# A change to a kernel

A Trainium2 kernel in raw Bass. Each change is traced through the code before it is run; then its result is given, and at the end why.

## The inputs

From the reference program:

~~~python
D_MODEL = 1024
BATCH = 1
SEQ = 256
DEPTH = 2
ATTN_WIDTH = D_MODEL // 2
HEAD_DIM = 64
N_ATTN_HEADS = ATTN_WIDTH // HEAD_DIM
DILATED_PATTERNS = ((128, 1), (512, 4), (2048, 16))
REL_BUCKETS = 32
REL_MAX_DISTANCE = 1024
SSM_WIDTH = D_MODEL - ATTN_WIDTH
SSM_GROUP = 16
SSM_GROUPS = SSM_WIDTH // SSM_GROUP
SSM_STATE = 64
STEP_MIN = 1e-3
STEP_MAX = 1e-1
PEER_HEADS = 8
PEER_KEYS = 128
PEER_EXPERTS = PEER_KEYS * PEER_KEYS
PEER_QUERY_DIM = 128
PEER_TOPK = 16
PEER_CHUNK = 128
EPS = 1e-6
NEG_INF = -1e30
kernel_name = "hybrid_dilated_attn_s5_peer_encoder"
_drawn_inputs = setup_inputs
def setup_inputs(seed: int = 0) -> dict:
    key = jax.random.key(seed)
    ks = jax.random.split(key, 24)
    f32 = jnp.float32
    def nrm(k, shape, scale):
        return jax.random.normal(k, shape, f32) * scale
    mix_in = 3 * ATTN_WIDTH + SSM_WIDTH
    ssm_shape = (DEPTH, 2, SSM_GROUPS, SSM_STATE)
    return {
        "x": nrm(ks[0], (BATCH, SEQ, D_MODEL), 1.0),
        "w_in": nrm(ks[1], (DEPTH, D_MODEL, mix_in), D_MODEL ** -0.5),
        "w_out": nrm(ks[2], (DEPTH, D_MODEL, D_MODEL), D_MODEL ** -0.5),
        "rel_bias": nrm(ks[3], (REL_BUCKETS, N_ATTN_HEADS), 0.5),
        "g_attn": 1.0 + nrm(ks[4], (DEPTH, ATTN_WIDTH), 0.05),
        "g_ssm": 1.0 + nrm(ks[5], (DEPTH, SSM_WIDTH), 0.05),
        "norm_mix": 1.0 + nrm(ks[6], (DEPTH, D_MODEL), 0.05),
        "norm_ffn": 1.0 + nrm(ks[7], (DEPTH, D_MODEL), 0.05),
        "lam_re": -0.5 + nrm(ks[8], ssm_shape, 0.01),
        "lam_im": math.pi * jnp.arange(SSM_STATE, dtype=f32) + nrm(ks[9], ssm_shape, 0.01),
        "log_step": jax.random.uniform(ks[10], (DEPTH, 2, SSM_GROUPS), f32,
                                       minval=math.log(STEP_MIN), maxval=math.log(STEP_MAX)),
        "b_re": nrm(ks[11], (DEPTH, 2, SSM_GROUPS, SSM_STATE, SSM_GROUP), (2 * SSM_GROUP) ** -0.5),
        "b_im": nrm(ks[12], (DEPTH, 2, SSM_GROUPS, SSM_STATE, SSM_GROUP), (2 * SSM_GROUP) ** -0.5),
        "c_re": nrm(ks[13], (DEPTH, 2, SSM_GROUPS, SSM_GROUP, SSM_STATE), (2 * SSM_STATE) ** -0.5),
        "c_im": nrm(ks[14], (DEPTH, 2, SSM_GROUPS, SSM_GROUP, SSM_STATE), (2 * SSM_STATE) ** -0.5),
        "d_skip": nrm(ks[15], (DEPTH, SSM_WIDTH), 1.0),
        "w_glu": nrm(ks[16], (DEPTH, SSM_WIDTH, 2 * SSM_WIDTH), SSM_WIDTH ** -0.5),
        "w_query": nrm(ks[17], (DEPTH, D_MODEL, PEER_HEADS * PEER_QUERY_DIM), D_MODEL ** -0.5),
        "sub_keys": nrm(ks[18], (DEPTH, 2, PEER_HEADS, PEER_KEYS, PEER_QUERY_DIM // 2),
                         (PEER_QUERY_DIM // 2) ** -0.5),
        "expert_u": nrm(ks[19], (DEPTH, PEER_EXPERTS, D_MODEL), D_MODEL ** -0.5),
        "expert_v": nrm(ks[20], (DEPTH, PEER_EXPERTS, D_MODEL), PEER_HEADS ** -0.5),
        "norm_final": 1.0 + nrm(ks[21], (D_MODEL,), 0.05),
    }
def setup_inputs(seed=0):
    import zlib
    import numpy as np
    out = dict(_drawn_inputs(seed))
    spreads = {}
    factors = {}
    for name, (base, spread) in spreads.items():
        noise = np.random.default_rng([zlib.crc32(name.encode()), seed]).standard_normal(out[name].shape)
        drawn = base * np.exp(spread * noise) if base else spread * noise
        out[name] = __import__('jax').numpy.asarray(drawn.astype(out[name].dtype))
    for name, factor in factors.items():
        out[name] = (out[name] * factor).astype(out[name].dtype)
    return out
~~~

## The kernel

This version passes the check below. Parts that the changes do not touch are left out, as marked.

~~~python
import concourse.bass as bass
from concourse import mybir
from contextlib import ExitStack
F32 = mybir.dt.float32
F32R = mybir.dt.float32r
U32 = mybir.dt.uint32
ALU = mybir.AluOpType
ACT = mybir.ActivationFunctionType
AX = mybir.AxisListType
P = 128
D = 1024
S = 256
DEPTH = 2
AW = 512
# ... lines 15 to 17 left out
DC = D // P
TT = S // P
NT = 8
PH = 8
PK = 128
TOPK = 16
# ... lines 24 to 28 left out
INV_TWO_PI = 0.15915494309189535
TWO_PI_BELOW = 6.28318501
HALF_PI = 1.5707963267948966
# ... lines 32 to 37 stand in the diff
    with ctx:
        def sb(name, shape, dt=F32):
            return ctx.enter_context(nc.sbuf_tensor(name, shape, dt))
        def sem(name):
            return ctx.enter_context(nc.semaphore(name))
        cst = sb("cst", [P, NCONST])
        ident, antiident, iota = cst[:, 0:P], cst[:, P:2 * P], cst[:, 2 * P:3 * P]
        steps_ab = cst[:, 3 * P:3 * P + 32]
        iota16 = cst[:, 2 * P:2 * P + TOPK]
        gain = sb("gain", [P, 28])
# ... lines 48 to 56 stand in the diff
        w_hl = [sb(f"w_hl{i}", [P, 2, S], F32R) for i in range(2)]
# ... lines 58 to 63 stand in the diff
        def take(words):
            at[0] += words
            assert at[0] <= PK * S
            return arena[:, at[0] - words:at[0]]
        xs_f = take(TT * D)
        xs = xs_f.rearrange("p (a n) -> p a n", a=TT)
# ... lines 70 to 82 stand in the diff
        tab = take(2 * NT * S).rearrange("p (s n t) -> p s n t", s=2, n=NT)
        turn_f = take(2 * 2 * S)
        turn = turn_f.rearrange("p (s r t) -> p s r t", s=2, r=2)
        turn2 = take(2 * 2 * S).rearrange("p (s r t) -> p s r t", s=2, r=2)
        drive = take(2 * 2 * S).rearrange("p (s r t) -> p s r t", s=2, r=2)
        state = take(2 * 2 * S).rearrange("p (s r t) -> p s r t", s=2, r=2)
        outc = take(2 * 2 * S).rearrange("p (s r t) -> p s r t", s=2, r=2)
        outs = take(2 * 2 * S).rearrange("p (s r t) -> p s r t", s=2, r=2)
        w_out_sb = arena[:, big:big + DC * D].rearrange("p (k n) -> p k n", k=DC)
        xn = arena[:, big:big + TT * D].rearrange("p (a n) -> p a n", a=TT)
        b_f = take(NT * 2 * P)
        b_sb = b_f.rearrange("p (n r m) -> p n r m", n=NT, r=2)
        mixT = b_f.rearrange("p (k t) -> p k t", k=DC)
        c_raw = take(NT * 2 * 32).rearrange("p (n r m) -> p n r m", n=NT, r=2)
        c_sb = take(3 * NT * 32).rearrange("p (j n m) -> p j n m", j=3, n=NT)
        probs_f = take(4 * S)
        probs = probs_f.rearrange("p (s t) -> p s t", s=4)
# ... lines 100 to 106 stand in the diff
        par = take(3 * 32).rearrange("p (k n) -> p k n", k=3)
        sm = take(24 * 32).rearrange("p (k n) -> p k n", k=24)
        stat = take(32)
        sel0 = at[0]
        wq_slot = bias_f[:, 0:2048].rearrange("p (s k n) -> p s k n", s=2, k=DC)
        key_slot = bias_f[:, 2048:2048 + 2 * P].rearrange("p (s n) -> p s n", s=2)
        at[0] = big
        def again(words):
            return take(words)
        qh = again(S)
        sc = again(2 * TT * PK).rearrange("p (b a n) -> p b a n", b=2, a=TT)
        sc2 = again(2 * TT * PK).rearrange("p (b a n) -> p b a n", b=2, a=TT)
# ... lines 119 to 128 left out
        sel = again(3 * TT * PH * TOPK).rearrange("p (k a h j) -> p k a h j", k=3, a=TT, h=PH)
# ... lines 130 to 136 left out
        ps = ctx.enter_context(nc.psum_tensor("ps", [P, 8, 512], F32))
# ... lines 138 to 150 left out
        s_layer = sem("s_layer")
# ... lines 152 to 155 left out
        s_hT = sem("s_hT")
# ... lines 157 to 162 left out
        s_proj = sem("s_proj")
# ... lines 164 to 167 left out
        s_c = sem("s_c")
        s_bu = sem("s_bu")
        s_pp = sem("s_pp")
        s_drive = sem("s_drive")
        s_state = sem("s_state")
        s_outs = sem("s_outs")
        s_outc = sem("s_outc")
        s_y = sem("s_y")
        s_ysum = sem("s_ysum")
        s_yT = sem("s_yT")
# ... lines 178 to 180 left out
        s_ptr = sem("s_ptr")
        s_pT = sem("s_pT")
        s_pv = sem("s_pv")
        s_attn = sem("s_attn")
# ... lines 185 to 194 left out
        s_spill = sem("s_spill")
        s_wq = [sem(f"s_wq{i}") for i in range(2)]
        s_q = sem("s_q")
        s_qh = sem("s_qh")
        s_sc = sem("s_sc")
        s_sc_sb = sem("s_sc_sb")
        s_sc_used = sem("s_sc_used")
        s_topd = sem("s_topd")
        s_gexp = sem("s_gexp")
        s_sel = sem("s_sel")
        s_seltr = sem("s_seltr")
        s_selT = sem("s_selT")
        s_hhi = sem("s_hhi")
# ... lines 208 to 214 stand in the diff
        s_u_hi = sem("s_u_hi")
        s_v_hi = sem("s_v_hi")
        s_u_lo = sem("s_u_lo")
        s_v_lo = sem("s_v_lo")
        s_u_mm = sem("s_u_mm")
        s_v_mm = sem("s_v_mm")
        s_gelu = sem("s_gelu")
        s_wt = sem("s_wt")
# ... lines 223 to 227 left out
        def col(ap, i, n=1):
            return ap[:, bass.ds(i, n)]
# ... lines 230 to 232 left out
        def _(sp):
# ... lines 234 to 241 left out
            overlap = bass.AP(toep_d, 0, [[1, P], [TOEP, NH], [1, 3 * P]])
            def load_u(l, c, s):
                sp.dma_start(u_raw[s][:, :, :], expert_u[bass.ds(l * PK + c, 1), :, :]
                             .rearrange("o p n -> (o p) n").rearrange("p (k n) -> p k n", k=DC)).then_inc(s_u_ld[s], 16)
            def load_v(l, c, s):
                sp.dma_start(v_raw[s][:, :], expert_v[bass.ds(l * PK + c, 1), :, :]
                             .rearrange("o p n -> (o p) n")).then_inc(s_v_ld[s], 16)
            with sp.Fori(0, DEPTH) as l:
                sp.wait_ge(s_layer, 1 + l)
                sp.dma_start(gain[:, :], gains[bass.ds(l, 1), :, :].rearrange("o p n -> (o p) n"))\
                    .then_inc(s_gain, 16)
                sp.dma_start(par, ssm_par[bass.ds(l, 1), :, :, :].rearrange("o p k n -> (o p) k n"))\
                    .then_inc(s_par, 16)
# ... lines 255 to 261 stand in the diff
                    sp.dma_start(w_slot_f, w_in[bass.ds(it, 1), :, :].rearrange("o p n -> (o p) n"))\
                        .then_inc(s_w, 16)
                    sp.wait_ge(s_bu, 1 + it * NT)
                    sp.dma_start(b_f, ssm_b[bass.ds(it, 1), :, :].rearrange("o p n -> (o p) n"))\
                        .then_inc(s_bc, 16)
                    sp.wait_ge(s_c, 1 + it)
                    sp.dma_start(c_raw, ssm_c[bass.ds(it, 1), :, :].rearrange("o p n -> (o p) n")
                                 .rearrange("p (n r m) -> p n r m", n=NT, r=2)).then_inc(s_bc, 16)
                sp.wait_ge(s_proj, 1 + (l + 1) * 3 * NQ)
                sp.dma_start(w_glu_sb, w_glu[bass.ds(l, 1), :, :].rearrange("o p n -> (o p) n")
                             .rearrange("p (k n) -> p k n", k=4)).then_inc(s_wglu, 16)
                sp.wait_ge(s_y, 1 + (l + 1) * NT * NQ)
                sp.dma_start(w_out_sb, w_out[bass.ds(l, 1), :, :].rearrange("o p n -> (o p) n")
# ... lines 275 to 297 stand in the diff
            sp.dma_start(gfin, norm_final.partition_broadcast(P)).then_inc(s_gfin, 16)
            sp.wait_ge(s_fin, 1)
            sp.dma_start(out.rearrange("(a p) n -> p a n", p=P), xn).then_inc(s_out, 16)
            sp.wait_ge(s_out, 16)
        @block.tensor
        def _(pe):
# ... lines 304 to 306 left out
            def transposes(src, sem_done):
                for c in range(DC):
# ... lines 309 to 313 left out
            with pe.Fori(0, DEPTH) as l:
# ... lines 315 to 317 left out
                with pe.Fori(0, NQ) as q:
                    it = l * NQ + q
                    pe.wait_ge(s_hT, (2 * l + 1) * DC)
                    pe.wait_ge(s_bias, 16 * (l + 1))
                    pe.wait_ge(s_w, 16 * (it + 1))
                    pe.wait_ge(s_attn, 1 + it)
                    pe.wait_ge(s_pT, 1 + it * 2)
                    for kind, bank, o in ((3, 4, 0), (0, 0, 0), (1, 0, S)):
# ... lines 326 to 328 left out
                        if kind != 0:
                            m.then_inc(s_proj, 1)
# ... lines 331 to 334 left out
                    m.then_inc(s_proj, 1)
                    def b_product(n):
                        if n < 2:
                            pe.wait_ge(s_pp, 1 + it * NT)
                        else:
                            pe.wait_ge(s_pp, 1 + it * NT + n - 1)
# ... lines 341 to 343 left out
                        m.then_inc(s_bu, 1)
                    def c_product(n):
                        pe.wait_ge(s_outc, 1 + it * NT + n + 1)
# ... lines 347 to 353 left out
                        m.then_inc(s_y, 1)
# ... lines 355 to 362 left out
                    def prob_transposes(head):
# ... lines 364 to 369 left out
                        m.then_inc(s_ptr, 1)
                    def values(head):
                        pe.wait_ge(s_pT, 1 + it * 2 + head + 1)
# ... lines 373 to 385 left out
                    pe.wait_ge(s_ysum, 1 + it)
                    pe.wait_ge(s_c, 1 + it + 1)
# ... lines 388 to 398 left out
                pe.wait_ge(s_yT, 1 + NQ * (l + 1))
                pe.wait_ge(s_attn, 1 + NQ * (l + 1))
# ... lines 401 to 408 left out
                transposes(mixn, s_mixtr)
                pe.wait_ge(s_mixT, (l + 1) * DC)
                pe.wait_ge(s_wout, 16 * (l + 1))
                for a in range(TT):
                    for half in range(2):
                        for k in range(DC):
                            m = pe.matmul(ps[:, 4 + 2 * a + half, :], mixT[:, k, a * P:(a + 1) * P],
                                          w_out_sb[:, k, half * 512:(half + 1) * 512],
                                          start=(k == 0), stop=(k == DC - 1))
# ... lines 418 to 460 stand in the diff
                            m = pe.matmul(ps[:, 4 + s, 0:S], u_hl[s][:, wp, k, :], h_hl[:, hp_, k, :],
                                          start=(k == 0 and j == 0), stop=(k == DC - 1 and j == 2))
                    m.then_inc(s_u_mm, 1)
                def down(c, s, first=False, last=False):
                    n = l * PK + c
                    pe.wait_ge(s_v_lo, n + 1)
                    pe.wait_ge(s_wt, n + 1)
                    terms = ((0, 0), (0, 1), (1, 0))
                    for a in range(TT):
                        for j, (wp, vp) in enumerate(terms):
                            for half in range(2):
                                m = pe.matmul(ps[:, 2 * a + half, :], w_hl[s][:, wp, a * P:(a + 1) * P],
# ... lines 473 to 488 stand in the diff
            def fenced():
                act.activation(fence[0:1, 0:1], fence[0:1, 1:2], ACT.Copy)
            act.wait_ge(s_toep_mm, 1)
            act.activation(toep_sb, ps[0:NH, 0, :], ACT.Copy).then_inc(s_toep_sb, 1)
# ... lines 493 to 495 left out
            with act.Fori(0, DEPTH) as l:
                act.wait_ge(s_xin, 16)
                act.wait_ge(s_layer, 1 + l)
# ... lines 499 to 514 left out
                for c in range(DC):
                    act.wait_ge(s_tr, l * DC + c // 2 + 1)
                    act.activation(hT[:, c, :], ps[:, c // 2, (c % 2) * S:(c % 2 + 1) * S], ACT.Copy,
                                   scale=g_mix[:, c:c + 1]).then_inc(s_hT, 1)
                with act.Fori(0, NQ) as q:
# ... lines 520 to 526 left out
                    act.wait_ge(s_proj, 1 + it * 3 + 1)
                    act.wait_ge(s_ysum, 1 + it)
                    act.activation(uT, ps[:, 4, 0:S], ACT.Copy).then_inc(s_u_sb, 1)
                    act.activation(uTr, ps[:, 4, 0:S][:, ::-1], ACT.Copy).then_inc(s_u_sb, 1)
                    act.wait_ge(s_proj, 1 + it * 3 + 2)
                    act.activation(qT, ps[:, 0, 0:S], ACT.Copy, scale=HD ** -0.5).then_inc(s_qkv_sb, 1)
                    act.activation(kT, ps[:, 0, S:2 * S], ACT.Copy).then_inc(s_qkv_sb, 1)
                    act.wait_ge(s_proj, 1 + it * 3 + 3)
# ... lines 535 to 543 left out
                    for head in range(2):
                        act.wait_ge(s_ptr, 1 + it * 2 + head + 1)
                        act.activation(pT, ps[:, 4, :].rearrange("p (s a n) -> p s a n", s=2, a=TT), ACT.Copy)\
                            .then_inc(s_pT, 1)
                    act.drain()
                    act.wait_ge(s_ysum, 1 + it + 1)
                    fenced()
                    act.activation(yT[:, bass.ds(q, 1), :].rearrange("p o n -> p (o n)"), ysum[:, 1, :],
                                   ACT.Gelu).then_inc(s_yT, 1)
# ... lines 553 to 555 left out
                act.wait_ge(s_attn, 1 + NQ * (l + 1))
# ... lines 557 to 565 left out
                for c in range(DC):
                    act.wait_ge(s_mixtr, l * (DC // 2) + c // 2 + 1)
                    act.activation(mixT[:, c, :], ps[:, c // 2, (c % 2) * S:(c % 2 + 1) * S], ACT.Copy,
# ... lines 569 to 576 left out
                for c in range(DC):
                    act.wait_ge(s_tr, l * DC + DC // 2 + c // 2 + 1)
                    act.activation(hT[:, c, :], ps[:, c // 2, (c % 2) * S:(c % 2 + 1) * S], ACT.Copy,
# ... lines 580 to 635 stand in the diff
                if a:
                    act.drain()
                squares(xs[:, a, :], D, a, turn_f)
            act.drain()
            act.activation(stat[:, 2:4], stat[:, 0:2], ACT.Sqrt, bias=eps_c, scale=1.0 / D).then_inc(s_rms, 1)
        @block.vector
        def _(dve):
            dve.memset(rel_sb, 1.0).then_inc(s_relones, 1)
# ... lines 644 to 652 stand in the diff
            with dve.Fori(0, DEPTH) as l:
                dve.wait_ge(s_rms, 3 * l + 1)
                dve.reciprocal(stat[:, 4:6], stat[:, 2:4])
# ... lines 656 to 723 left out
                with dve.Fori(0, NQ) as q:
# ... lines 725 to 728 left out
                    dve.wait_ge(s_outc, 1 + it * NT)
                    dve.wait_ge(s_tr, l * DC + DC // 2)
# ... lines 731 to 734 left out
                    tt(tab[:, 0, :, :], tab[:, 0, :, :], tab[:, 1, :, :], ALU.subtract).then_inc(s_turns, 1)
# ... lines 736 to 738 left out
                    def turn_in(n):
                        s = n % 2
                        dve.wait_ge(s_bu, 1 + it * NT + n + 1)
                        if n < 2:
                            dve.wait_ge(s_drive, 1 + it * NT)
                        else:
                            dve.wait_ge(s_drive, 1 + it * NT + n - 1)
                        src = ps[:, 5 + s, :].rearrange("p (r t) -> p r t", r=2)
                        tt(turn[:, s, :, :], src, two(1, n), ALU.mult)
                        tt(turn2[:, s, :, :], src, two(0, n), ALU.mult).then_inc(s_pp, 1)
                    def scan(n):
                        s = n % 2
                        dve.wait_ge(s_drive, 1 + it * NT + n + 1)
                        if n < 2:
                            dve.wait_ge(s_y, 1 + it * NT)
                        else:
                            dve.wait_ge(s_y, 1 + it * NT + n - 1)
                        r_all = col(mag, q * NT + n).broadcast_to([P, S])
                        for r in range(2):
                            dve.tensor_tensor_scan(state[:, s, r, :], r_all, drive[:, s, r, :], 0.0,
                                                   ALU.mult, ALU.add).then_inc(s_state, 1)
                        dve.wait_ge(s_state, 1 + 2 * (it * NT + n + 1))
# ... lines 761 to 766 left out
                    def attn_out():
# ... lines 768 to 774 left out
                        m.then_inc(s_attn, 1)
# ... lines 776 to 784 left out
                    dve.wait_ge(s_y, 1 + (it + 1) * NT)
                    dve.scalar_tensor_tensor(ysum[:, 0, :], uT, col(d_skip, q), ps[:, 7, 0:S], ALU.mult, ALU.add)
                    dve.drain()
                    dve.wait_ge(s_yT, 1 + it)
                    tt(ysum[:, 1, :], ysum[:, 0, :], ps[:, 7, S:2 * S][:, ::-1], ALU.add).then_inc(s_ysum, 1)
# ... lines 790 to 799 left out
                for a in range(TT):
                    for half in range(2):
                        dve.wait_ge(s_wo, 4 * l + 2 * a + half + 1)
# ... lines 803 to 812 left out
                tt(h_hl[:, 1, :, :], hT, h_hl[:, 0, :, :].bitcast(F32), ALU.subtract).then_inc(s_hlo, 1)
# ... lines 814 to 824 left out
                    for a, b, v, i in zip(src, spare, vals, idx):
                        m = dve.max_index(i[:, 8:16], v[:, 8:16], b)
                    return m
# ... lines 828 to 834 stand in the diff
                        .then_inc(s_sc_used, 1)
                    dve.drain()
                    dve.tensor_copy(i16, i16u)
# ... lines 838 to 851 left out
                    for b in range(2):
                        for a in range(TT):
                            tt(pick[:, b, a, :, :], rank[:, b, a, :].unsqueeze(2).broadcast_to([P, 16, 16]),
                               over(iota16, 16), ALU.is_equal)
# ... lines 856 to 858 left out
                            tt(pick[:, b, a, :, :], pick[:, b, a, :, :], over(i16[:, b, a, :], 16), ALU.mult)
                    dve.drain()
                    for b in range(2):
# ... lines 862 to 868 stand in the diff
                dve.reciprocal(gsum, gsum)
# ... lines 870 to 917 stand in the diff
                        o = xs[:, a, half * 512:(half + 1) * 512]
                        m = tt(o, o, ps[:, 2 * a + half, :], ALU.add)
                m.then_inc(s_layer, 1)
# ... lines 921 to 927 left out
            m.then_inc(s_fin, 1)
        @block.gpsimd
# ... lines 930 to 935 stand in the diff
                    def f(i):
                        return sm[:, i, bass.ds(q * NT, NT)].unsqueeze(2).broadcast_to([P, NT, 32])
# ... lines 938 to 940 left out
                    pool.wait_ge(s_ptr, 1 + it * 2)
# ... lines 942 to 946 left out
                    pool.wait_ge(s_y, 1 + it * NT)
                    tt(c_sb[:, 0, :, :], c_tmp[:, 0, :, :], c_tmp[:, 1, :, :], ALU.subtract)
                    tt(c_sb[:, 1, :, :], c_tmp[:, 1, :, :], c_tmp[:, 0, :, :], ALU.subtract)
                    tt(c_sb[:, 2, :, :], c_tmp[:, 2, :, :], c_tmp[:, 3, :, :], ALU.add).then_inc(s_c, 1)
                    def drives(n):
                        s = n % 2
                        pool.wait_ge(s_pp, 1 + it * NT + n + 1)
                        if n < 2:
                            pool.wait_ge(s_state, 1 + 2 * it * NT)
                        else:
                            pool.wait_ge(s_state, 1 + 2 * (it * NT + n - 1))
                        tt(drive[:, s, 0, :], turn[:, s, 0, :], turn2[:, s, 1, :], ALU.add)
                        tt(drive[:, s, 1, :], turn[:, s, 1, :], turn2[:, s, 0, :], ALU.subtract)\
                            .then_inc(s_drive, 1)
                    drives(0)
                    for n in range(NT):
                        if n + 1 < NT:
                            drives(n + 1)
                        pool.wait_ge(s_state, 1 + 2 * (it * NT + n + 1))
                        if n < 2:
                            pool.wait_ge(s_y, 1 + it * NT)
                        else:
# ... lines 969 to 974 stand in the diff
    import concourse.bacc as bacc
    from concourse.bass_utils import run_bass_kernel_spmd
# ... lines 977 to 982 left out
    a_w_in = lay(w_in, (L, DC, P, 4, NQ, P), (0, 4, 2, 1, 3, 5), (L * NQ, P, DC * 512))
    a_w_out = lay(w_out, (L, DC, P, D), (0, 2, 1, 3), (L, P, DC * D))
    a_w_glu = lay(w_glu, (L, 4, P, D), (0, 2, 1, 3), (L, P, 4 * D))
    a_w_query = lay(w_query, (L, DC, P, PH, P), (0, 3, 2, 1, 4), (L * PH, P, DC * P))
# ... lines 987 to 1036 left out
~~~

## The check

Each version is built for the chip and then run in the instruction-level simulator with its race detector on. The run must end, and the outputs must be finite and agree with the reference within bounds. A version can fail by a data race, a semaphore race, a deadlock, NaN or inf, wrong values, a read of memory that it has not written, or a refusal by the build. The simulator fills memory that was never written with NaN and refuses most reads of bytes that still belong to an earlier tile.

## Change 1, to the kernel above

~~~diff
--- before.py
+++ after.py
@@ -32,6 +32,8 @@
 LOWEST = -3.0e38
 NCONST = 3 * P + 32
 TOEP = 2 * S
+EARLY = 32
+HOT = 8
 def encoder(nc, x, w_in, w_out, w_glu, w_query, keys, expert_u, expert_v, rel_bias, gains,
             norm_final, ssm_par, ssm_b, ssm_c, consts, bucket_rows, out):
     ctx = ExitStack()
@@ -48,9 +50,8 @@
         g_mix, g_ffn, g_cat, d_skip = gain[:, 0:8], gain[:, 8:16], gain[:, 16:24], gain[:, 24:28]
         tiny = sb("tiny", [P, 4])
         eps_c, half_pi_c = tiny[:, 0:1], tiny[:, 1:2]
-        fence = sb("fence", [P, 2])
+        fence = sb("fence", [P, 3])
         sel_T = sb("sel_T", [P, 3, S])
-        hot = sb("hot", [P, 4, 2, P])
         h_hl = sb("h_hl", [P, 2, DC, S], F32R)
         u_hl = [sb(f"u_hl{i}", [P, 2, DC, P], F32R) for i in range(2)]
         v_hl = [sb(f"v_hl{i}", [P, 2, D], F32R) for i in range(2)]
@@ -58,6 +59,8 @@
         u_raw = [sb(f"u_raw{i}", [P, DC, P]) for i in range(2)]
         v_raw = [sb(f"v_raw{i}", [P, D]) for i in range(2)]
         act_w = sb("act_w", [P, 2, S])
+        hot1 = v_raw[0][:, :].rearrange("p (j n) -> p j n", j=HOT)
+        hot2 = v_raw[1][:, :].rearrange("p (j n) -> p j n", j=HOT)
         arena = sb("arena", [P, PK * S])
         gates = arena[:, :].rearrange("p (c t) -> p c t", t=S)
         at = [0]
@@ -70,13 +73,15 @@
         w_slot_f = take(DC * 512)
         w_slot = w_slot_f.rearrange("p (k m n) -> p k m n", k=DC, m=4)
         w_glu_sb = w_slot_f.rearrange("p (k n) -> p k n", k=4)
-        hT_f = take(DC * S)
-        hT = hT_f.rearrange("p (k t) -> p k t", k=DC)
-        mixn = hT_f.rearrange("p (a n) -> p a n", a=TT)
         slots = take(4 * S)
         uT, uTr, qT, kT = (slots[:, i * S:(i + 1) * S] for i in range(4))
         ssm = slots.rearrange("p (a n) -> p a n", a=TT)
         v_sb = take(TT * P).rearrange("p (a n) -> p a n", a=TT)
+        attn = take(TT * AW).rearrange("p (a n) -> p a n", a=TT)
+        assert at[0] >= EARLY * S
+        hT_f = take(DC * S)
+        hT = hT_f.rearrange("p (k t) -> p k t", k=DC)
+        mixn = hT_f.rearrange("p (a n) -> p a n", a=TT)
         bias_f = take(NH * 3 * P)
         bias = bias_f.rearrange("p (h n) -> p h n", h=NH)
         big = at[0]
@@ -100,7 +105,6 @@
         c_tmp = probs_f.rearrange("p (j n m) -> p j n m", j=4, n=NT)
         angle_t = probs_f.rearrange("p (n j) -> p n j", j=32)
         pT = take(2 * S).rearrange("p (s a t) -> p s a t", s=2, a=TT)
-        attn = take(TT * AW).rearrange("p (a n) -> p a n", a=TT)
         yT = take(4 * S).rearrange("p (k t) -> p k t", k=4)
         ysum = take(2 * S).rearrange("p (s t) -> p s t", s=2)
         angle = take(NQ * NT * 32).rearrange("p (n j) -> p n j", j=32)
@@ -208,7 +212,7 @@
         s_hlo = sem("s_hlo")
         s_hot = sem("s_hot")
         s_hot_free = sem("s_hot_free")
-        s_gmm = sem("s_gmm")
+        s_gmul = sem("s_gmul")
         s_gates = sem("s_gates")
         s_u_ld = [sem(f"s_u_ld{i}") for i in range(2)]
         s_v_ld = [sem(f"s_v_ld{i}") for i in range(2)]
@@ -255,7 +259,6 @@
                 sp.dma_start(bias, overlap).then_inc(s_bias, 16)
                 for s in range(2):
                     load_u(l, s, s)
-                    load_v(l, s, s)
                 with sp.Fori(0, NQ) as q:
                     it = l * NQ + q
                     sp.wait_ge(s_proj, 1 + it * 3)
@@ -275,23 +278,39 @@
                              .rearrange("p (k n) -> p k n", k=DC)).then_inc(s_wout, 16)
                 sp.wait_ge(s_x1, l + 1)
                 sp.dma_start(x_d.ap(), xs_f).then_inc(s_spill, 16)
-                with sp.Fori(0, PH // 2) as hp:
+                def load_head(h, s):
+                    ih = l * PH + h
+                    sp.dma_start(wq_slot[:, s, :, :], w_query[bass.ds(ih, 1), :, :]
+                                 .rearrange("o p n -> (o p) n").rearrange("p (k n) -> p k n", k=DC))\
+                        .then_inc(s_wq[s], 16)
+                    sp.dma_start(key_slot[:, s, :], keys[bass.ds(ih, 1), :, :]
+                                 .rearrange("o p n -> (o p) n")).then_inc(s_wq[s], 16)
+                def next_u(c, s):
+                    sp.wait_ge(s_u_lo, l * PK + c - 1)
+                    load_u(l, c, s)
+                def next_v(c, s):
+                    sp.wait_ge(s_v_lo, l * PK + c - 1)
+                    load_v(l, c, s)
+                for s in range(2):
+                    load_head(s, s)
+                with sp.Fori(0, PH // 2 - 1) as hp:
                     for s in range(2):
-                        ih = l * PH + hp * 2 + s
-                        if s == 0:
-                            sp.wait_ge(s_sc, 1 + ih)
-                        sp.dma_start(wq_slot[:, s, :, :], w_query[bass.ds(ih, 1), :, :]
-                                     .rearrange("o p n -> (o p) n").rearrange("p (k n) -> p k n", k=DC))\
-                            .then_inc(s_wq[s], 16)
-                        sp.dma_start(key_slot[:, s, :], keys[bass.ds(ih, 1), :, :]
-                                     .rearrange("o p n -> (o p) n")).then_inc(s_wq[s], 16)
-                with sp.Fori(0, PK // 2 - 1) as i:
+                        for j in range(4):
+                            next_u(hp * 8 + s * 4 + j + 2, j % 2)
+                        sp.wait_ge(s_sc, 1 + l * PH + hp * 2 + s + 1)
+                        load_head(hp * 2 + s + 2, s)
+                for j in range(8):
+                    next_u(EARLY - 8 + j + 2, j % 2)
+                sp.wait_ge(s_gates, 4 + (l + 1) * (S // 4))
+                for s in range(2):
+                    load_v(l, s, s)
+                with sp.Fori(0, EARLY // 2) as i:
                     for s in range(2):
-                        n = l * PK + i * 2 + s + 1
-                        sp.wait_ge(s_u_lo, n)
-                        load_u(l, i * 2 + s + 2, s)
-                        sp.wait_ge(s_v_lo, n)
-                        load_v(l, i * 2 + s + 2, s)
+                        next_v(i * 2 + s + 2, s)
+                with sp.Fori(0, (PK - EARLY) // 2 - 1) as i:
+                    for s in range(2):
+                        next_u(i * 2 + s + EARLY + 2, s)
+                        next_v(i * 2 + s + EARLY + 2, s)
                 sp.wait_ge(s_wt, (l + 1) * PK)
                 sp.dma_start(xs_f, x_d.ap()).then_inc(s_xback, 16)
             sp.wait_ge(s_layer, 1 + DEPTH)
@@ -418,43 +437,10 @@
                         m.then_inc(s_wo, 1)
                 pe.wait_ge(s_xn, 2 * l + 2)
                 transposes(xn, s_tr)
-                with pe.Fori(0, PH // 2) as hp:
-                    for s in range(2):
-                        ih = l * PH + hp * 2 + s
-                        if s == 0:
-                            pe.wait_ge(s_hT, (2 * l + 2) * DC)
-                        pe.wait_ge(s_wq[s], 32 * (l * (PH // 2) + hp + 1))
-                        for k in range(DC):
-                            m = pe.matmul(ps[:, 4 + s, 0:S], wq_slot[:, s, k, :], hT[:, k, :],
-                                          start=(k == 0), stop=(k == DC - 1))
-                        m.then_inc(s_q, 1)
-                        pe.wait_ge(s_qh, ih + 1)
-                        pe.wait_ge(s_sc_sb, 1 + ih)
-                        for half in range(2):
-                            for a in range(TT):
-                                m = pe.matmul(ps[:, half, a * PK:(a + 1) * PK],
-                                              qh[half * 64:half * 64 + 64, a * P:(a + 1) * P],
-                                              key_slot[half * 64:half * 64 + 64, s, :], start=True, stop=True)
-                        m.then_inc(s_sc, 1)
-                pe.wait_ge(s_sel, l + 1)
-                for k in range(3):
-                    for a in range(TT):
-                        m = pe.transpose(ps[:, 2 + k // 2, (k % 2) * S + a * P:(k % 2) * S + (a + 1) * P],
-                                         sel[:, k, a, :, :].rearrange("p h j -> p (h j)"), ident)
-                m.then_inc(s_seltr, 1)
-                with pe.Fori(0, S // 8) as i:
-                    for j in range(8):
-                        tok = l * S + i * 8 + j
-                        if j % 4 == 0:
-                            pe.wait_ge(s_gates, (l * (S // 8) + i) * 2 + j // 4 + 1)
-                        pe.wait_ge(s_hot, tok + 1)
-                        m = pe.matmul(ps[:, 6 + j // 4, (j % 4) * P:(j % 4 + 1) * P], hot[:, j % 4, 1, :],
-                                      hot[:, j % 4, 0, :], start=True, stop=True)
-                        m.then_inc(s_hot_free, 1)
                 def up(c, s):
                     n = l * PK + c
                     pe.wait_ge(s_u_lo, n + 1)
-                    pe.wait_ge(s_gelu, 1 + (l * PK if isinstance(c, int) else n - 1))
+                    pe.wait_ge(s_gelu, 2 + n - 1)
                     terms = ((0, 0), (0, 1), (1, 0))
                     for k in range(DC):
                         for j, (wp, hp_) in enumerate(terms):
@@ -473,16 +459,58 @@
                                               v_hl[s][:, vp, half * 512:(half + 1) * 512],
                                               start=(first and j == 0), stop=(last and j == 2))
                     m.then_inc(s_v_mm, 1)
-                pe.wait_ge(s_hlo, l + 1)
-                pe.wait_ge(s_selT, l + 1)
-                up(0, 0)
-                up(1, 1)
+                with pe.Fori(0, PH // 2) as hp:
+                    for s in range(2):
+                        ih = l * PH + hp * 2 + s
+                        if s == 0:
+                            pe.wait_ge(s_hT, (2 * l + 2) * DC)
+                        pe.wait_ge(s_wq[s], 32 * (l * (PH // 2) + hp + 1))
+                        for k in range(DC):
+                            m = pe.matmul(ps[:, 6, 0:S], wq_slot[:, s, k, :], hT[:, k, :],
+                                          start=(k == 0), stop=(k == DC - 1))
+                        m.then_inc(s_q, 1)
+                        pe.wait_ge(s_hlo, l + 1)
+                        for j in range(2):
+                            up(hp * 8 + s * 4 + j, j)
+                        pe.wait_ge(s_qh, ih + 1)
+                        pe.wait_ge(s_sc_sb, 1 + ih)
+                        for half in range(2):
+                            for a in range(TT):
+                                m = pe.matmul(ps[:, half, a * PK:(a + 1) * PK],
+                                              qh[half * 64:half * 64 + 64, a * P:(a + 1) * P],
+                                              key_slot[half * 64:half * 64 + 64, s, :], start=True, stop=True)
+                        m.then_inc(s_sc, 1)
+                        for j in range(2):
+                            up(hp * 8 + s * 4 + j + 2, j)
+                pe.wait_ge(s_sel, l + 1)
+                for k in range(3):
+                    for a in range(TT):
+                        m = pe.transpose(ps[:, 2 + k // 2, (k % 2) * S + a * P:(k % 2) * S + (a + 1) * P],
+                                         sel[:, k, a, :, :].rearrange("p h j -> p (h j)"), ident)
+                m.then_inc(s_seltr, 1)
+                with pe.Fori(0, S // 16) as i:
+                    pe.wait_ge(s_selT, l + 1)
+                    for j in range(16):
+                        tok = l * S + i * 16 + j
+                        if j % 4 == 0:
+                            pe.wait_ge(s_gates, (l * (S // 16) + i) * 4 + j // 4 + 1)
+                        pe.wait_ge(s_hot, tok + 1)
+                        m = pe.matmul(ps[:, j // 4, (j % 4) * P:(j % 4 + 1) * P], hot2[:, j % HOT, :],
+                                      hot1[:, j % HOT, :], start=True, stop=True)
+                        m.then_inc(s_hot_free, 1)
                 down(0, 0, first=True)
-                with pe.Fori(0, PK // 2 - 1) as i:
-                    up(i * 2 + 2, 0)
-                    down(i * 2 + 1, 1)
-                    up(i * 2 + 3, 1)
-                    down(i * 2 + 2, 0)
+                down(1, 1)
+                with pe.Fori(0, EARLY // 2 - 1) as i:
+                    for s in range(2):
+                        down(i * 2 + s + 2, s)
+                up(EARLY, 0)
+                with pe.Fori(0, (PK - EARLY) // 2 - 1) as i:
+                    up(i * 2 + EARLY + 1, 1)
+                    down(i * 2 + EARLY, 0)
+                    up(i * 2 + EARLY + 2, 0)
+                    down(i * 2 + EARLY + 1, 1)
+                up(PK - 1, 1)
+                down(PK - 2, 0)
                 down(PK - 1, 1, last=True)
         @block.scalar
         def _(act):
@@ -580,56 +608,73 @@
                                    scale=g_ffn[:, c:c + 1]).then_inc(s_hT, 1)
                 act.drain()
                 act.activation(h_hl[:, 0, :, :], hT, ACT.Copy).then_inc(s_hhi, 1)
+                def high_u(c, s, pair):
+                    act.wait_ge(s_u_ld[s], 16 * (l * (PK // 2) + pair + 1))
+                    act.wait_ge(s_u_mm, 2 + l * PK + c - 1)
+                    act.activation(u_hl[s][:, 0, :, :], u_raw[s][:, :, :], ACT.Copy).then_inc(s_u_hi, 1)
+                def high_v(c, s, pair):
+                    act.wait_ge(s_v_ld[s], 16 * (l * (PK // 2) + pair + 1))
+                    act.wait_ge(s_v_mm, 2 + l * PK + c - 1)
+                    act.activation(v_hl[s][:, 0, :], v_raw[s][:, :], ACT.Copy).then_inc(s_v_hi, 1)
+                def gelu_early(c, s):
+                    act.drain()
+                    act.wait_ge(s_u_mm, 2 + l * PK + c + 1)
+                    fenced()
+                    act.activation(gates[:, bass.ds(c, 1), :].rearrange("p o t -> p (o t)"), ps[:, 4 + s, 0:S],
+                                   ACT.Gelu).then_inc(s_gelu, 1)
+                def gelu(c, s):
+                    n = l * PK + c
+                    act.wait_ge(s_u_mm, 2 + n + 1)
+                    act.wait_ge(s_wt, n - 1)
+                    act.activation(act_w[:, s, :], ps[:, 4 + s, 0:S], ACT.Gelu).then_inc(s_gelu, 1)
+                high_u(0, 0, 0)
+                high_u(1, 1, 0)
                 with act.Fori(0, PH // 2) as hp:
                     for s in range(2):
                         ih = l * PH + hp * 2 + s
+                        if s == 0:
+                            act.wait_ge(s_spill, 16 * (l + 1))
                         act.wait_ge(s_q, ih + 1)
-                        act.activation(qh, ps[:, 4 + s, 0:S], ACT.Copy).then_inc(s_qh, 1)
+                        act.activation(qh, ps[:, 6, 0:S], ACT.Copy).then_inc(s_qh, 1)
+                        for j in range(2):
+                            c = hp * 8 + s * 4 + j
+                            gelu_early(c, j)
+                            high_u(c + 2, j, hp * 4 + s * 2 + 1)
                         act.wait_ge(s_sc, 1 + ih + 1)
                         act.wait_ge(s_sc_used, 1 + ih)
                         act.activation(sc, ps[:, 0:2, 0:S].rearrange("p b (a n) -> p b a n", a=TT), ACT.Copy)\
                             .then_inc(s_sc_sb, 1)
+                        for j in range(2):
+                            c = hp * 8 + s * 4 + j + 2
+                            gelu_early(c, j)
+                            high_u(c + 2, j, hp * 4 + s * 2 + 2)
                 act.wait_ge(s_topd, l + 1)
                 act.activation(sel[:, 2, :, :, :], sel[:, 2, :, :, :], ACT.Exp).then_inc(s_gexp, 1)
                 act.wait_ge(s_seltr, l + 1)
                 act.activation(sel_T[:, 0:2, :], ps[:, 2, :].rearrange("p (k t) -> p k t", k=2), ACT.Copy)
                 act.activation(sel_T[:, 2, :], ps[:, 3, 0:S], ACT.Copy).then_inc(s_selT, 1)
-                act.wait_ge(s_spill, 16 * (l + 1))
-                with act.Fori(0, S // 8) as i:
-                    for j in range(2):
+                with act.Fori(0, S // 16) as i:
+                    for j in range(4):
                         act.drain()
-                        act.wait_ge(s_hot_free, 4 + l * S + i * 8 + 4 * j + 4)
+                        act.wait_ge(s_gmul, (l * (S // 16) + i) * 4 + j + 1)
                         fenced()
-                        act.activation(gates[:, :, bass.ds(i * 8 + j * 4, 4)],
-                                       ps[:, 6 + j, :].rearrange("p (t c) -> p c t", c=PK), ACT.Copy)\
-                            .then_inc(s_gates, 1)
-                def split_high(c, pair, s):
-                    n = l * PK + c
-                    act.wait_ge(s_u_ld[s], 16 * (l * (PK // 2) + pair + 1))
-                    if not (isinstance(c, int) and c < 2):
-                        act.wait_ge(s_u_mm, n - 1)
-                    act.activation(u_hl[s][:, 0, :, :], u_raw[s][:, :, :], ACT.Copy).then_inc(s_u_hi, 1)
-                    act.wait_ge(s_v_ld[s], 16 * (l * (PK // 2) + pair + 1))
-                    if not (isinstance(c, int) and c < 2):
-                        act.wait_ge(s_v_mm, 1 + n - 1)
-                    act.activation(v_hl[s][:, 0, :], v_raw[s][:, :], ACT.Copy).then_inc(s_v_hi, 1)
-                def gelu(c, s):
-                    n = l * PK + c
-                    act.wait_ge(s_u_mm, n + 1)
-                    if not (isinstance(c, int) and c < 2):
-                        act.wait_ge(s_wt, n - 1)
-                    act.activation(act_w[:, s, :], ps[:, 4 + s, 0:S], ACT.Gelu).then_inc(s_gelu, 1)
-                act.wait_ge(s_v_mm, 1 + l * PK)
-                split_high(0, 0, 0)
-                split_high(1, 0, 1)
-                for s in range(2):
-                    gelu(s, s)
-                    split_high(s + 2, 1, s)
-                with act.Fori(0, PK // 2 - 2) as i:
+                        act.activation(gates[:, EARLY:PK, bass.ds(i * 16 + j * 4, 4)],
+                                       ps[:, j, :].rearrange("p (t c) -> p c t", c=PK)[:, EARLY:PK, :],
+                                       ACT.Copy).then_inc(s_gates, 1)
+                high_v(0, 0, 0)
+                high_v(1, 1, 0)
+                with act.Fori(0, EARLY // 2 - 1) as i:
                     for s in range(2):
-                        gelu(i * 2 + s + 2, s)
-                        split_high(i * 2 + s + 4, i + 2, s)
+                        high_v(i * 2 + s + 2, s, i + 1)
+                high_v(EARLY, 0, EARLY // 2)
+                with act.Fori(0, (PK - EARLY) // 2 - 1) as i:
+                    for s in range(2):
+                        c = i * 2 + s + EARLY
+                        gelu(c, s)
+                        high_u(c + 2, s, i + EARLY // 2 + 1)
+                        high_v(c + 1, 1 - s, i + EARLY // 2 + s)
                 gelu(PK - 2, 0)
+                high_v(PK - 1, 1, PK // 2 - 1)
                 gelu(PK - 1, 1)
             act.wait_ge(s_layer, 1 + DEPTH)
             for a in range(TT):
@@ -644,9 +689,11 @@
             dve.memset(fence[:, :], 0.0)
             dve.memset(eps_c, EPS)
             dve.memset(half_pi_c, HALF_PI).then_inc(s_memset, 1)
-            dve.sem_inc(s_hot_free, 4)
-            dve.sem_inc(s_gates, 2)
-            for counter in (s_layer, s_proj, s_bu, s_c, s_attn, s_pT, s_pp, s_drive, s_y, s_state, s_outc, s_ysum, s_yT, s_ptr, s_sc, s_sc_sb, s_sc_used, s_v_mm, s_gelu):
+            dve.sem_inc(s_hot_free, HOT)
+            dve.sem_inc(s_gates, 4)
+            for counter in (s_u_mm, s_v_mm, s_gelu):
+                dve.sem_inc(counter, 2)
+            for counter in (s_layer, s_proj, s_bu, s_c, s_attn, s_pT, s_pp, s_drive, s_y, s_state, s_outc, s_ysum, s_yT, s_ptr, s_sc, s_sc_sb, s_sc_used):
                 dve.sem_inc(counter, 1)
             def tt(o, a, b, op):
                 return dve.tensor_tensor(o, a, b, op)
@@ -828,7 +875,7 @@
                 with dve.Fori(0, PH) as h:
                     ih = l * PH + h
                     dve.wait_ge(s_sc_sb, 1 + ih + 1)
-                    dve.memset(fence[:, 0:1], 0.0)
+                    dve.memset(fence[:, 2:3], 0.0)
                     pairs = [(b, a) for b in range(2) for a in range(TT)]
                     top16([sc[:, b, a, :] for b, a in pairs], [sc2[:, b, a, :] for b, a in pairs],
                           [t16[:, b, a, :] for b, a in pairs], [i16u[:, b, a, :] for b, a in pairs])\
@@ -862,7 +909,7 @@
                         dve.tensor_reduce(sel[:, b, :, bass.ds(h, 1), :].rearrange("p a o j -> p a (o j)"),
                                           pick[:, b, :, :, :], AX.X, ALU.add)
                     dve.drain()
-                dve.memset(fence[:, 0:1], 0.0).then_inc(s_topd, 1)
+                dve.memset(fence[:, 2:3], 0.0).then_inc(s_topd, 1)
                 dve.wait_ge(s_gexp, l + 1)
                 dve.tensor_reduce(gsum, sel[:, 2, :, :, :], AX.X, ALU.add)
                 dve.drain()
@@ -870,48 +917,66 @@
                 dve.drain()
                 tt(sel[:, 2, :, :, :], sel[:, 2, :, :, :], gsum.unsqueeze(3).broadcast_to([P, TT, PH, TOPK]),
                    ALU.mult).then_inc(s_sel, 1)
-                with dve.Fori(0, S // 8) as i:
+                with dve.Fori(0, S // 16) as i:
                     dve.wait_ge(s_selT, l + 1)
-                    for j in range(8):
-                        tok = l * S + i * 8 + j
-                        dve.wait_ge(s_hot_free, tok + 1)
-                        t = i * 8 + j
-                        dve.tensor_scalar(hot[:, j % 4, 0, :], iota, col(sel_T[:, 0, :], t),
-                                          col(sel_T[:, 2, :], t), ALU.is_equal, ALU.mult)
-                        dve.tensor_scalar(hot[:, j % 4, 1, :], iota, col(sel_T[:, 1, :], t), None,
-                                          ALU.is_equal).then_inc(s_hot, 1)
-                def split_low(c, s):
-                    n = l * PK + c
-                    dve.wait_ge(s_u_hi, n + 1)
-                    tt(u_hl[s][:, 1, :, :], u_raw[s][:, :, :], u_hl[s][:, 0, :, :].bitcast(F32), ALU.subtract)\
-                        .then_inc(s_u_lo, 1)
-                    dve.wait_ge(s_v_hi, n + 1)
+                    def gated_rows(g):
+                        for j in range(4 * g, 4 * g + 4):
+                            dve.wait_ge(s_hot_free, l * S + i * 16 + j + 1)
+                            t = i * 16 + j
+                            dve.tensor_scalar(hot1[:, j % HOT, :], iota, col(sel_T[:, 0, :], t),
+                                              col(sel_T[:, 2, :], t), ALU.is_equal, ALU.mult)
+                            dve.tensor_scalar(hot2[:, j % HOT, :], iota, col(sel_T[:, 1, :], t), None,
+                                              ALU.is_equal).then_inc(s_hot, 1)
+                    def gate_early(g):
+                        dve.wait_ge(s_gelu, 2 + l * PK + EARLY)
+                        dve.wait_ge(s_hot_free, HOT + l * S + i * 16 + 4 * g + 4)
+                        place = gates[:, 0:EARLY, bass.ds(i * 16 + g * 4, 4)]
+                        tt(place, place, ps[:, g, :].rearrange("p (t c) -> p c t", c=PK)[:, 0:EARLY, :],
+                           ALU.mult).then_inc(s_gmul, 1)
+                    gated_rows(0)
+                    gated_rows(1)
+                    gate_early(0)
+                    gated_rows(2)
+                    gate_early(1)
+                    gated_rows(3)
+                    gate_early(2)
+                    gate_early(3)
+                def low_v(c, s):
+                    dve.wait_ge(s_v_hi, l * PK + c + 1)
                     tt(v_hl[s][:, 1, :], v_raw[s][:, :], v_hl[s][:, 0, :].bitcast(F32), ALU.subtract)\
                         .then_inc(s_v_lo, 1)
+                def weights_early(c, s):
+                    dve.wait_ge(s_v_mm, 2 + l * PK + c - 1)
+                    g = gates[:, bass.ds(c, 1), :].rearrange("p o t -> p (o t)")
+                    dve.tensor_scalar(w_hl[s][:, 0, :], g, 1.0, None, ALU.mult)
+                    dve.drain()
+                    tt(w_hl[s][:, 1, :], g, w_hl[s][:, 0, :].bitcast(F32), ALU.subtract).then_inc(s_wt, 1)
                 def weights(c, s):
                     n = l * PK + c
-                    dve.wait_ge(s_gelu, 1 + n + 1)
-                    if not (isinstance(c, int) and c < 2):
-                        dve.wait_ge(s_v_mm, 1 + n - 1)
+                    dve.wait_ge(s_gelu, 2 + n + 1)
+                    dve.wait_ge(s_v_mm, 2 + n - 1)
                     g = gates[:, bass.ds(c, 1), :].rearrange("p o t -> p (o t)")
                     tt(w_hl[s][:, 0, :], act_w[:, s, :], g, ALU.mult)
                     tt(act_w[:, s, :], act_w[:, s, :], g, ALU.mult)
                     dve.drain()
                     tt(w_hl[s][:, 1, :], act_w[:, s, :], w_hl[s][:, 0, :].bitcast(F32), ALU.subtract)\
                         .then_inc(s_wt, 1)
-                dve.wait_ge(s_gates, 2 + (l + 1) * (S // 4))
-                split_low(0, 0)
-                split_low(1, 1)
-                for s in range(2):
-                    weights(s, s)
-                    split_low(s + 2, s)
-                with dve.Fori(0, PK // 2 - 2) as i:
+                dve.drain()
+                with dve.Fori(0, EARLY // 2) as i:
                     for s in range(2):
-                        weights(i * 2 + s + 2, s)
-                        split_low(i * 2 + s + 4, s)
+                        weights_early(i * 2 + s, s)
+                        low_v(i * 2 + s, s)
+                low_v(EARLY, 0)
+                with dve.Fori(0, (PK - EARLY) // 2 - 1) as i:
+                    dve.wait_ge(s_gates, 4 + (l + 1) * (S // 4))
+                    for s in range(2):
+                        c = i * 2 + s + EARLY
+                        weights(c, s)
+                        low_v(c + 1, 1 - s)
                 weights(PK - 2, 0)
+                low_v(PK - 1, 1)
                 weights(PK - 1, 1)
-                dve.wait_ge(s_v_mm, 1 + (l + 1) * PK)
+                dve.wait_ge(s_v_mm, 2 + (l + 1) * PK)
                 dve.wait_ge(s_xback, 16 * (l + 1))
                 for a in range(TT):
                     for half in range(2):
@@ -930,6 +995,10 @@
         def _(pool):
             def tt(o, a, b, op):
                 return pool.tensor_tensor(o, a, b, op)
+            def low_u(l, c, s):
+                pool.wait_ge(s_u_hi, l * PK + c + 1)
+                tt(u_hl[s][:, 1, :, :], u_raw[s][:, :, :], u_hl[s][:, 0, :, :].bitcast(F32), ALU.subtract)\
+                    .then_inc(s_u_lo, 1)
             with pool.Fori(0, DEPTH) as l:
                 with pool.Fori(0, NQ) as q:
                     it = l * NQ + q
@@ -969,6 +1038,12 @@
                             pool.wait_ge(s_y, 1 + it * NT + n - 1)
                         tt(outc[:, n % 2, :, :], state[:, n % 2, :, :], over(tab[:, 1, n, :], 2), ALU.mult)\
                             .then_inc(s_outc, 1)
+                with pool.Fori(0, EARLY // 2 + 1) as i:
+                    for s in range(2):
+                        low_u(l, i * 2 + s, s)
+                with pool.Fori(0, (PK - EARLY) // 2 - 1) as i:
+                    for s in range(2):
+                        low_u(l, i * 2 + s + EARLY + 2, s)
 def kernel(x, w_in, w_out, rel_bias, g_attn, g_ssm, norm_mix, norm_ffn, lam_re, lam_im, log_step,
            b_re, b_im, c_re, c_im, d_skip, w_glu, w_query, sub_keys, expert_u, expert_v, norm_final):
     import numpy as np
~~~

### Trace

1. Hunks in order.
   - Constants `EARLY = 32`, `HOT = 8`.
   - `fence` goes to 3 columns and `hot` is removed. `hot1`/`hot2` are views of `v_raw[0]`/`v_raw[1]`.
   - Arena: `attn` moves ahead of `hT_f`, under an assert.
   - `s_gmm` becomes `s_gmul`.
   - SP: V loads are deferred, U loads are spread among the head loads, and the loop bounds are new.
   - PE: `up` for chunks 0..31 goes inside the head loop, the query moves to bank 6, gate matmuls use banks 0..3, and the down loop is restructured.
   - ACT: `high_u`, `high_v`, `gelu_early`; gate copies cover chunks 32..127.
   - DVE: initial counts change; `gate_early`, `low_v`, `weights_early` are new.
   - Pool: `low_u`.

2. Arena space. xs 2048 + w_slot 4096 + slots 1024 + v_sb 256 + attn 1024 = 8448 words, so `assert at[0] >= EARLY * S` holds (8192). hT starts at 8448, bias at 10496, and `big` moves from 12544 to 13568. The total of the takes is unchanged because `attn` only moves. w_out_sb spans `big` to `big`+8192, which is exactly tab, turn, turn2, drive and state, as before. The selection area loses 1024 words below `sel0`; some of its takes are left out, but the printed ones are a few thousand words in a gap of roughly 18,000.

3. Does an early gelu overwrite live data? Chunks 0..31 are words 0..8191: xs, w_slot/w_glu, slots, v_sb and part of attn. The SP spill reads xs, and ACT has `act.wait_ge(s_spill, 16 * (l + 1))` before the first head. The other tenants feed the mix, which precedes `s_x1`, which precedes the spill. hT, the query weights, scores and `sel` lie above word 8448. Nothing used by the heads is hit.

4. Does `hot` in `v_raw` collide with V loads? Each v_raw is 1024 words, 8 × 128, F32, so the shape fits. V loads now follow `sp.wait_ge(s_gates, 4 + (l + 1) * (S // 4))`: 4 initial plus 64 groups per layer. The last `s_gates` follows the last `s_gmul`, which follows `s_hot_free` of the last token. In layer 1, DVE rewrites v_raw after its own `low_v(127)`, whose `s_v_hi` wait covers ACT's read. The load is ordered both ways.

5. Gate loop by numbers. `s_hot_free` starts at 8; token 8 waits 9, met by matmul 0, the previous user of slot 0. PE's group G waits `s_gates` ≥ G+1; with 4 initial, that is group G−4 copied, the same bank. `gate_early(0)` waits 8+4, i.e. matmuls 0..3 done. Tokens 0..7 were already issued, so PE can reach it. Tokens 8..11 need only matmuls 0..3. Last trip i=15: group 63 waits 64 in layer 0, group 59 copied.
   Can DVE and ACT read one bank together, which the Trainium skill's PSUM page calls a collision? ACT waits `s_gmul` for that same group, after DVE's read. PE is then on other banks.

6. First occupancy of banks 0..3. Scores in banks 0 and 1 were copied before DVE could finish selecting (`s_sc_sb`), and DVE precedes `s_sel`. Banks 2 and 3 are read before `s_selT`, which PE waits for. For `down(0)`, `weights_early` has no `s_gates` wait: could it write bank 3 under ACT's last copy? `down(0)` also needs `s_v_lo` 1, from `s_v_hi`, from the V load, which follows all of `s_gates`. That chain closes it.

7. Gate values. `gelu_early` stores chunk c as [expert within chunk, token]. The gate matmul puts the second index on partitions and the first in columns; the `"p (t c) -> p c t"` view is multiplied over columns 0..31 by DVE, and 32..127 copied by ACT, [P,96,4] to [P,96,4]. `gate_early` has one PSUM input and one SBUF input, within VectorE's limit of one PSUM tensor. It waits `s_gelu` ≥ 2+l*128+32, so all early gelus are in place, and the `dve.drain()` separates its writes from `weights_early`. The two gate writers touch disjoint chunks.

8. U pipeline. SP loads 0,1, then 2..25 in three trips, 26..33 after, then 34..127 in 47 trips. ACT: high 0,1; head trips c+2 give 2..33; the late loop 34..127. At hp=3, s=1, second half, c=30,31, pair = 12+2+2 = 16 for chunks 32,33: correct. Late i=0: chunk 34, pair 17. Pool: 17 pairs give 0..33, then 34..127. PE: ups 0..31 in heads, then 32, 33..126, 127. `up(n)` waits `s_gelu` 2+n−1, which is gelu n−2; `high_u(c)` waits `s_u_mm` for up c−2. SP's reload waits `s_u_lo` for chunk c−2, after both readers.

9. Does the head loop deadlock? Head 0: ACT's high 0,1 precede it; Pool lowers them; PE does query, up 0, up 1; ACT copies qh, does gelu 0, then high 2, whose load needs only low 0. PE scores, then up 2,3 need high 2,3, issued before ACT's `s_sc` wait. SP's load 5 needs low 3, available; then it waits for head 0's score and loads head 2. Head 1's weights are preloaded. Middle: head 3's load follows U load 9, needing low 7, high 7 from head 1's first half. Last: loads 32,33 need low 30,31, from head 7's first half; ACT needs those loads in its second half. No cycle.

10. V and late loops. high_v order is 0,1; 2..31; 32; 33..126; 127, with pair i+16+s for c+1: i=0 gives 33→16 and 34→17. low_v has the same order. Weights are 0..31, 32..125, 126, 127. PE: down 0..31, up 32, then up 33, down 32, up 34, down 33. ACT: gelu 32, high_u 34, high_v 33 (needs down 31), gelu 33, high_u 35, high_v 34 (needs down 32). Down 32 needs weights 32 and low_v 32, both available. SP's `next_v(35)` needs low_v 33, which follows weights 32. The end runs 126, 127 on matching slots.

11. Semaphore starts: `s_u_mm`, `s_v_mm`, `s_gelu` are each 2 and no longer in the list of ones. Their first producer increments depend on earlier waits, so no alternative increment satisfies the initial waits. Final `s_v_mm` is 2+(l+1)*128, the wait's number.

12. Fence. ACT's `fenced()` writes column 0 and reads column 1 during heads, when DVE also memsets. DVE now uses `fence[:, 2:3]`: disjoint. Query bank 6 is reused only after `s_qh`; ups use banks 4 and 5, whose output-projection readers precede hT.

13. Pool operands. `low_u` reads and writes SBUF only, a tensor_tensor subtract, which Pool already runs. Its F32R output is new there; the Trainium skill does not say more of it than that GpSimd does elementwise work in SBUF. Its overwrite of the low half follows `s_u_hi`, itself after up c−2.

14. Weighing: no printed line yields a race, a stall or a wrong value. The riskiest access is the reuse of v_raw and banks 0..3, closed by SP's `s_gates` wait before `load_v`. The residue is Pool's F32R write and unseen lines. The forecast is a pass.

Verdict before the run: it passes the check (chance of passing: 83 in 100).

### Result

The version passed the check.

## Why change 1 passed

A near version failed with a data race:

~~~text
RaceCondition: Single-core race (core 0)
READ(arena) without proper synchronization with prior op WRITE(arena) which is DVE instruction #1218, but this READ is only synchronized with DVE instructions through #1217.
Prior Instruction I-3169 : DVE TensorTensor out=[dt.float32@arena_set:R[DVE_tmp_3170][[32768, 128], [256, 32], [1, 4]]] in=[dt.float32@arena_set:R[DVE_tmp_3170][[32768, 128], [256, 32], [1, 4]], dt.float32@ps_set+1024:[[4096, 128], [1, 32], [128, 4]]] op=AluOpType.mult  update:S[s_gmul]++1
[cut]
~~~

From that version to this one:

~~~diff
--- before.py
+++ after.py
@@ -962,4 +962,5 @@
                     tt(w_hl[s][:, 1, :], act_w[:, s, :], w_hl[s][:, 0, :].bitcast(F32), ALU.subtract)\
                         .then_inc(s_wt, 1)
+                dve.drain()
                 with dve.Fori(0, EARLY // 2) as i:
                     for s in range(2):
~~~

The easiest place to break is on VectorE, where the in-place gating meets its first reader. `gate_early(3)` writes chunks 0 to 31 of `gates` at the end of each trip; after the last trip `weights_early(0, 0)` reads chunk 0. Its only wait, `dve.wait_ge(s_v_mm, 2 + l * PK + c - 1)`, is already met and says nothing about `gates`. The line that orders the two is `dve.drain()` before the `weights_early` loop.

The near version differs only by that line. Its message names the write: a multiply into `arena` over 32 chunks by 4 tokens, input at `ps_set+1024` (bank 2), with `update:S[s_gmul]`. That is `gate_early(2)`. The reader is cut off; likely it is the first read of `g` in `weights_early`. "only synchronized with DVE instructions through #1217" fits: `gate_early(3)` waits for matmuls that follow `gated_rows(3)`, which orders DVE up to there and no further.

The rule comes from the message, and the Trainium skill's VectorE page agrees that the automatic per-op DRAIN does not make a same-engine read-after-write safe. That page measured one intervening op removing staleness; the checker still flags #1218, which has `gate_early(3)` after it. Chip behaviour: not run.

The trace in hindsight. The forecast was right. Step 7 decided it: it named the `dve.drain()` that "separates its writes from `weights_early`", the very line the near version lacks. No step that the pass rests on is false; step 11's "no longer in the list of ones" fits `s_v_mm` and `s_gelu` only, because `s_u_mm` was never in that list and started at 0 before the change. Step 14 called `v_raw` and banks 0 to 3 the riskiest access; the near run shows that the `gates` handover depends on a single line as well. The pass settles, for the simulator and build, the F32R output of `low_u` on Pool left open in step 13, and the selection space of step 2, which rested partly on left-out takes.

To carry over. When a change makes one VectorE instruction read what the same engine has just written in place, look for an explicit drain or a completion wait between them; a wait already met by initial counts, or one on another buffer's progress that orders VectorE only up to an instruction ahead of the write, does not order that pair.
